# A change to a kernel

A Trainium2 kernel in raw Bass. Each change is traced through the code before it is run; then its result is given, and at the end why.

## The inputs

From the reference program:

~~~python
D_MODEL = 1024
BATCH = 1
SEQ = 256
DEPTH = 2
MEM_LEN = 256
HEAD_DIM = 64
ROPE_THETA = 10000.0
NORM_EPS = 1e-6
BLOCK = 128
SWA_HEADS = 8
SWA_KV_HEADS = 2
SWA_WINDOW = 128
MLA_HEADS = 8
MLA_Q_RANK = 384
MLA_KV_RANK = 256
MLA_NOPE_DIM = 64
MLA_ROPE_DIM = 32
MLA_V_DIM = 64
A_Q = SWA_HEADS * HEAD_DIM
A_KV = SWA_KV_HEADS * HEAD_DIM
EVEN_IN = A_Q + 2 * A_KV + MLA_Q_RANK + MLA_KV_RANK + MLA_ROPE_DIM
EVEN_SPLITS = [A_Q, A_Q + A_KV, A_Q + 2 * A_KV, A_Q + 2 * A_KV + MLA_Q_RANK,
               A_Q + 2 * A_KV + MLA_Q_RANK + MLA_KV_RANK]
EVEN_OUT = SWA_HEADS * HEAD_DIM + MLA_HEADS * MLA_V_DIM
DIL_HEADS = D_MODEL // HEAD_DIM
DIL_PATTERNS = ((128, 1), (512, 4), (2048, 16))
X_HEADS = 4
X_HEAD_DIM = 128
FFN_HIDDEN = -(-8 * D_MODEL // (3 * 256)) * 256
GRID_W = 64
CTX_LEN = 256
EPS = 1e-6
POOL_WINDOWS = (2, 4, 8, 16)
POOL_GROUPS = 4
POOL_GROUP_DIM = D_MODEL // 16
POOL_WIDTH = POOL_GROUPS * POOL_GROUP_DIM
SGU_CHUNK = 128
SGU_HEADS = 4
NA_KH = 8
def setup_inputs(seed=0):
    out = dict(first_inputs(seed))
    for name, value in second_inputs(seed + 1).items():
        if name != "x":
            out[name + "_2"] = value
    return out
def setup_inputs(seed=0):
    import zlib
    import numpy as np
    out = dict(_drawn_inputs(seed))
    spreads = {}
    factors = {'l0_mix_norm': 8.0,
     'l0_sinks': 7.463,
     'l0_q_norm': 8.0,
     'l0_kv_norm': 8.0,
     'l0_x_norm': 8.0,
     'l0_mem_norm': 8.0,
     'l0_ffn_norm': 6.231,
     'l1_mix_norm': 8.0,
     'l1_x_norm': 8.0,
     'l1_mem_norm': 8.0,
     'l1_ffn_norm': 6.571,
     'ctx_2': 21.48,
     'pool_scale_2': 2.708,
     'na_rpb_2': 7.528,
     'c_ctx_2': 8.0}
    for name, (base, spread) in spreads.items():
        noise = np.random.default_rng([zlib.crc32(name.encode()), seed]).standard_normal(out[name].shape)
        drawn = base * np.exp(spread * noise) if base else spread * noise
        out[name] = jnp.asarray(drawn.astype(out[name].dtype))
    for name, factor in factors.items():
        out[name] = (out[name] * factor).astype(out[name].dtype)
    return out
~~~

## The kernel

This version passes the check below. Parts that the changes do not touch are left out, as marked.

~~~python
from contextlib import ExitStack
import numpy as np
import concourse.bass as bass
from concourse import mybir
F32 = mybir.dt.float32
F32R = mybir.dt.float32r
I32 = mybir.dt.int32
ACT = mybir.ActivationFunctionType
ALU = mybir.AluOpType
AX = mybir.AxisListType
P = 128
D = 1024
KD = D // P
S = 256
NB = S // P
NEG = -1.0e30
EPS = 1e-6
SWA_H, MLA_H, DIL_H, X_H, NA_H = 8, 8, 16, 4, 8
FFN1 = 2816
FFN2 = 4096
BANK = 512
SLOT = 2048
NRAW = 2
# ... lines 24 to 35 stand in the diff
         ("final_g_2", 8)]
VEC_B = [("c_2", 8), ("c_ctx_2", 8), ("b_mod_2", 96), ("pool_scale_2", 4)]
def vec_columns():
    col = {}
    for base, vecs in ((0, VEC_A), (128, VEC_B)):
        at = base
        for name, rows in vecs:
            col[name] = at
            at += rows
        assert at - base <= 128
    return col
def constants():
    c = np.zeros((P, NCONST), np.float32)
    def put(name, a):
        lo, hi = CONST_COLS[name]
        c[:, lo:hi] = a
    put("ident", np.eye(P))
    put("ones", 1.0)
    rot64 = np.zeros((P, P))
    for h in range(2):
        for j in range(32):
            rot64[h * 64 + j, h * 64 + 32 + j] = -1.0
            rot64[h * 64 + 32 + j, h * 64 + j] = 1.0
    put("rot64", rot64.T)
    rot_mla = np.zeros((P, P))
    for j in range(16):
        rot_mla[64 + j, 80 + j] = -1.0
        rot_mla[80 + j, 64 + j] = 1.0
    put("rot_mla", rot_mla.T)
    rot_axial = np.zeros((P, P))
    for j in range(64):
        rot_axial[2 * j, 2 * j + 1] = -1.0
        rot_axial[2 * j + 1, 2 * j] = 1.0
    put("rot_axial", rot_axial.T)
# ... lines 70 to 72 left out
    put("window", np.tile(np.where(inside, 0.0, NEG), (2, 4)))
# ... lines 74 to 79 left out
    put("cos_axial", np.cos(ang))
    put("sin_axial", np.sin(ang))
    inv32 = (np.float32(10000.0) ** (-np.arange(0, 64, 2, dtype=np.float32) / np.float32(64))).astype(np.float32)
    put("freq64", np.tile(inv32, 4)[:, None])
# ... lines 84 to 86 left out
    put("freq_mla", f)
    spread = np.zeros((P, 4, P))
# ... lines 89 to 92 left out
def masks():
# ... lines 94 to 98 left out
    for window, dil in ((128, 1), (512, 4), (2048, 16)):
# ... lines 100 to 112 left out
def build(nc, A, out):
    vcol = vec_columns()
    ctx = ExitStack()
    with ctx:
        def sb(name, shape, dt=F32):
            return ctx.enter_context(nc.sbuf_tensor(name, shape, dt))
        def sem(name):
            return ctx.enter_context(nc.semaphore(name))
        XC = sb("resid", [P, KD, 2 * S])
        AT = sb("normed", [P, 2, KD, 2 * S], F32R)
# ... lines 123 to 126 left out
        WK = sb("work", [P, 6400])
        BIAS = sb("bias", [P, NB, NA_H, S])
        MASK = sb("mask", [P, 3 * BANK])
        CST = sb("cst", [P, NCONST])
        ROPE = sb("rope", [P, 4, S])
        SM = sb("scores", [P, 4, BANK])
        RSTD = sb("rstd", [P, 2 * S])
        PT = sb("probs_t", [P, 2, 2, BANK])
        VEC = sb("vec", [P, 256])
# ... lines 136 to 138 left out
        SINK = sb("sink", [P, 2, SWA_H])
        STAT = sb("stat", [P, 6, 8])
        EPSC = sb("eps", [P, 1])
        BN = sb("bn", [P, 4, 10])
        PSACC = [ctx.enter_context(nc.psum_tensor(f"acc{i}", [P, BANK], F32)) for i in range(4)]
# ... lines 144 to 146 left out
        SCRATCH = VEC[:, 117:128]
        SKEW = nc.dram_tensor("skew", [2, 120, 64, 127], F32, kind="Internal").ap()
        def const(name, rows=P):
            lo, hi = CONST_COLS[name]
            return CST[0:rows, lo:hi]
        ident, ones = const("ident"), const("ones")
# ... lines 153 to 162 left out
        TMP = view(PT, 2 * BANK, (2, BANK))
# ... lines 164 to 174 left out
        at_pair = Pair(AT[:, 0], AT[:, 1])
        nat = [wk(2048 * i, NB, D) for i in range(3)]
        raw_vec = wk(6144, 2, P)
        memt = view(BIAS, 2048, (KD, S))
# ... lines 179 to 193 left out
        sq1 = wk(4352, KD, S)
        sq_x = view(BIAS, 0, (KD, S))
# ... lines 196 to 217 left out
        def part(src, base, n, at=0):
# ... lines 219 to 316 left out
        for at, i in enumerate(landing):
# ... lines 318 to 321 left out
        none = bass.AP(tensor=SILC[:].tensor, offset=31, ap=[[KD * 32, P], [0, S]])
        def two_blocks(q, k, mask, v, dst, dv, h, sink=None, past=False):
            lo = 64 * (h % 2) if dv == 64 else 0
            masks = [none, none] if mask is None else [mask[:, 0:P] if past else mask[:, 0:S], mask[:, S:2 * S]]
            rows = [(0, 0, P if past else S, masks[0]), (1, S, S, masks[1])]
# ... lines 327 to 332 left out
            return dict(scores=[(q[:, 0:P], k[:, 0:P] if past else k, 0), (q[:, P:S], k, S)], rows=rows, nq=2,
                        turns=turns, sums=sums, at=(lo, dv, 0), sink=sink, first=P if past else S,
                        dst=dst if dv == P or h % 2 == 1 else None)
        causal, swa, dil = (MASK[:, BANK * i:BANK * (i + 1)] for i in range(3))
        swa_tasks = [two_blocks(halves(q_t(4, S), h, 0, S), swa_k[64 * (h % 2):64 * (h % 2) + 64, h // 4, :],
                                swa, [va[:, b, 64 * (h // 4):64 * (h // 4) + 64] for b in range(NB)],
                                ot.tiles(h // 2, h // 2 + 1), 64, h, sink=h, past=True) for h in range(SWA_H)]
# ... lines 340 to 348 left out
        def na_tasks(l):
            T = 2 * S if l == 0 else S
            q, k = q_t(4, T), k_t(4, 2 * S)
            def one_block(h, b):
                qb = halves(q, h, P * b, P * b + P)
                return dict(scores=[(qb, halves(k, h, S * i, S * i + S), S * i) for i in range(2)],
                            rows=[(0, S, S, none), (0, 0, S, BIAS[:, b, h, :])], nq=1,
# ... lines 356 to 365 left out
        def lots_before(tasks):
            return [sum(t["dst"] is not None for t in tasks[:i]) for i in range(len(tasks) + 1)]
        out_banks = {}
        def out_bank(first, lot):
            return out_banks[first][lot % len(out_banks[first])]
        def prob_slots(tasks):
# ... lines 372 to 377 stand in the diff
        w_full = [sem(f"w_full{i}") for i in range(NRAW)]
        w_high = sem("w_high_done")
        w_low = sem("w_low_done")
        w_free = sem("w_free")
        rows_copied = sem("rows_copied")
        cols_full = sem("cols_full")
        cols_free = sem("cols_free")
        acc_full = sem("acc_full")
        acc_free = [sem(f"acc_free{i}") for i in range(4)]
# ... lines 387 to 390 left out
        sq_done = sem("sq_done")
# ... lines 392 to 433 left out
        def table(t, row):
            def f(like):
                a = t(row)
                return bass.AP(tensor=a.tensor, offset=a.offset + like.start_partition() * a.ap[0][0],
                               ap=[[a.ap[0][0], like.shape[0]], [0, like.shape[1]], [1, S]])
            return f
        sin64, cos64, sin_mla, cos_mla = (table(lambda i: ROPE[:, i, :], i) for i in range(4))
        sin_axial, cos_axial = table(const, "sin_axial"), table(const, "cos_axial")
        swa_raw = [q_t(4, S)[:, 2 * i:2 * i + 2, :] for i in range(2)] + [swa_k]
# ... lines 443 to 446 left out
            per = BANK // T
            return [dst.tiles(k, min(k + per, nt)) for k in range(0, nt, per)]
        def lead_chunks(dst):
            return [dst.tiles(0, 1), dst.tiles(1, 2)] + [dst.tiles(k, k + 2) for k in range(2, KD, 2)]
        def norm_chunks(T):
# ... lines 452 to 458 stand in the diff
                  "pair": 0, "rope": 0, "spread": 0}
            mm = nc.tensor.matmul
            waited = [0]
            def go():
                fence(pe, st)
            def take(kt, n, base=0):
# ... lines 465 to 469 left out
                return view(WH, SLOT * (s % NSPLIT), (SLOT,)), view(WL, SLOT * (s % NSPLIT), (SLOT,))
# ... lines 471 to 474 left out
            def bank():
                g = st["acc"]
                st["acc"] += 1
                if g >= 4:
                    pe.wait_ge(acc_free[g % 4], g // 4)
# ... lines 480 to 484 left out
            def product(dst, triples):
                n = len(triples)
                for i, ((lh, ll), (rh, rl)) in enumerate(triples):
# ... lines 488 to 491 left out
            def arriving(groups, ready):
                kt = len(groups[0][0][1])
                for k in range(kt):
                    need(ready(k))
                    for outs in groups:
                        for j, (dst, triples) in enumerate(outs):
# ... lines 498 to 503 left out
            def groups_of(groups, ready):
                if ready is None:
# ... lines 506 to 529 left out
            def project(n, src, T=S, ready=None, m=2, kt=KD):
                for i in range(n):
                    turned(grid(take(kt, m * P), kt, m * P), [P * j for j in range(m)], src, kt, T,
                           ready=ready if i == 0 else None)
                    used()
# ... lines 535 to 571 left out
            def mean_square(sq, nt, T):
                b, w = bank(), T // 4
                for k in range(nt):
                    st["sq"] += 1
                    pe.wait_ge(sq_done, st["sq"])
                    for j in range(4):
                        ins = mm(b[32 * j:32 * j + 32, 0:w], ones[:, 0:32], sq[:, k, w * j:w * j + w],
                                 start=k == 0, stop=k == nt - 1)
                ins.then_inc(acc_full, 1)
            def spread(T, at=0):
                w, sel = T // 4, const("spread")
                st["spread"] += 1
                pe.wait_ge(root_done, st["spread"])
# ... lines 585 to 588 left out
            def copied(g):
                pe.wait_ge(acc_free[g % 4], g // 4 + 1)
# ... lines 591 to 601 left out
            def attention(tasks, mods=0, lead=None, tail=None, keys=None, ropes=None, late=None):
# ... lines 603 to 642 left out
                pe.wait_ge(rope_done, turned_by if ropes is None else ropes)
# ... lines 644 to 646 left out
                cols, rows, spare = (PSACC[(st["acc"] + i) % 4] for i in (1, 2, 3))
                out_banks[first] = [PSO, spare, rows, PSS[0]] if pairs == 2 else [PSO, spare]
                part = None
                for j in range(pairs + 2):
# ... lines 651 to 664 left out
                    if j == pairs + 1 and tail is not None:
# ... lines 666 to 670 left out
                    if 0 < j <= mods:
                        modulate((rows, rows), cols)
                all_columns()
                if part is not None:
# ... lines 675 to 701 left out
            def turn_in(src):
                for j in range(4):
                    b = bank()
                    for i in range(2):
                        for t in range(NB):
                            ins = nc.tensor.transpose(b[:, (2 * i + t) * P:(2 * i + t + 1) * P],
                                                      src[:, t, P * (2 * j + i):P * (2 * j + i + 1)], ident)
                    ins.then_inc(acc_full, 1)
            def by_head_tile(n):
                base = st["store"] - n
                return lambda k: base + k + 1
            pe.wait_ge(first_in, 16 * FIRST)
            b = bank()
            nc.tensor.transpose(b[:, 0:117], raw_vec[0:117, 0, :], ident[0:117, 0:117])
            nc.tensor.transpose(b[:, 128:244], raw_vec[0:116, 1, :], ident[0:116, 0:116]).then_inc(acc_full, 1)
# ... lines 717 to 727 stand in the diff
                    spread(S)
                ready = by_tile(S)
# ... lines 730 to 739 stand in the diff
                        c = slice(P * t, P * t + P)
                        product(b[:, c], [((AT[:, 0, k, c], AT[:, 1, k, c]), (wh[:, k, 0:P], wl[:, k, 0:P]))
                                          for k in range(KD)])
                    product(b[0:96, S:2 * S], [((wh[:, k, 64:160], wl[:, k, 64:160]),
                                                (AT[:, 0, k, 0:S], AT[:, 1, k, 0:S])) for k in range(KD)])\
                        .then_inc(acc_full, 1)
                    used()
                    project(1, at_pair)
                    project(1, at_pair, m=1)
                    project(1, at_pair)
# ... lines 750 to 755 stand in the diff
                    need(st["store"])
                    turned(grid(take(3, 576), 3, 576), [96 * h for h in range(6)], cqn, 3, S, M=96)
                    used()
                    turned(grid(take(3, 192), 3, 192), [0, 96], cqn, 3, S, M=96)
                    used()
                    heads = lambda x, k: x[:, k, :].rearrange("p (h d) -> p h d", h=8)[:, :, 64:128]
                    def mla_lead():
                        wh, wl = w = grid(take(2, 1024), 2, 1024)
                        turned(w, [P * h for h in range(8)], ckvn, 2, S)
                        rotate(mla_raw, const("rot_mla"), "mla", st["acc"] - 5)
# ... lines 766 to 772 left out
                    attention(swa_tasks + mla_tasks, MODS, lead=mla_lead, tail=heads_product, late=SWA_H // 2)
                else:
                    for i in range(9):
                        if i < 8:
                            project(1, at_pair, ready=ready if i == 0 else None)
                        else:
                            values(1)
                        if i:
                            rotate(dil_raw[i - 1:i], const("rot64"), "dil", st["acc"] - 2 - (i > 1))
                    values(2)
                    attention(dil_tasks, MODS, lead=lambda: values(1), tail=heads_product)
                pe.wait_ge(cols_free, st["pair"])
                project(3, ot)
                project(1, at_pair.tokens(S, 2 * S))
                mean_square(sq1, KD, S)
                project(1, at_pair.tokens(S, 2 * S))
                spread(S)
                values(1, blocks=(2, 3))
                project(2, at_pair, ready=by_tile(S))
                attention(x_tasks, lead=lambda: values(1, blocks=(2, 3)), keys=st["acc"] - 2)
                project(2, ot, m=4, kt=4, ready=by_head_tile(4))
                mean_square(sq1, KD, S)
                spread(S)
# ... lines 796 to 798 left out
                for kind, c in ffn_turns:
                    tiles = FFN_CHUNKS[c][1]
                    if kind == "in":
                        project(tiles, at_pair, ready=ready)
# ... lines 803 to 811 left out
            for l in range(2):
# ... lines 813 to 835 left out
                for s in range(T // S):
                    g0 = st["acc"] - T // S
                    pe.wait_ge(acc_free[g0 % 4], g0 // 4 + 1)
# ... lines 839 to 923 left out
        def _(pool):
            st = {"phase": 0, "rot": 0, "task": 0, "acc": 0}
            go = lambda: fence(pool, st)
            nc.gpsimd.memset(EPSC[:], EPS).then_inc(pad_zero, 1)
            nc.gpsimd.memset(SILC[:], 0.0).then_inc(pad_zero, 1)
            def skew():
# ... lines 930 to 932 left out
                for l in range(2):
                    pool.dma_start(lines[:, l, 48:79],
                                   A["na_rpb_2"][l].rearrange("h r c -> (h r) c")).then_inc(skew_w, 16)
                pool.wait_ge(skew_w, 32)
                for i in range(16):
                    pool.wait_ge(w_low, ffn_split[0] + 2 * i)
                    l, j = i // 8, i % 8
                    src = bass.AP(tensor=WK[:].tensor, offset=127 * l, ap=[[6400, 120], [0, 8], [1, 127]])
                    pool.dma_start(SKEW[l][:, 8 * j:8 * j + 8, :], src).then_inc(skew_w, 16)
            def rope(raw, cosv, name):
                for g, r in zip(rotated[name], raw):
                    pool.wait_ge(acc_full, g + 1)
                    nc.gpsimd.tensor_tensor(r, r, cosv(r), ALU.mult).then_inc(rot_done, 1)
                    st["rot"] += 1
                    pool.wait_ge(rot_done, st["rot"])
            def attention(tasks, lead=None):
                slots, first = prob_slots(tasks), st["task"]
                for n, t in enumerate(tasks):
                    if n == 2 and lead is not None:
                        lead()
                    pool.wait_ge(inv_done, first + n + 1)
                    p = slots[n % len(slots)][:, 0:t["first"]]
                    nc.gpsimd.tensor_scalar(p, p, STAT[:, n % len(slots), 6:7], None, ALU.mult).then_inc(p_done, 1)
                st["task"] += len(tasks)
            def bias(l):
                if l == 0:
                    pool.wait_ge(skew_w, 16 * 18)
                for r in range(4):
                    for i in range(4):
                        src = bass.AP(tensor=SKEW.tensor, offset=(l * 120 + i + 7 - r) * 64 * 127 + 63,
                                      ap=[[126, 64], [15 * 64 * 127, NA_H], [1, 64]])
                        dst = BIAS[64 * (r % 2):64 * (r % 2) + 64, r // 2, :, 64 * i:64 * i + 64]
                        pool.dma_start(dst, src).then_inc(bias_in, 16)
                pool.wait_ge(bias_in, 16 * 16 * (l + 1))
                win = const("window")
                every = bass.AP(tensor=win.tensor, offset=win.offset, ap=[list(win.ap[0]), [0, NB * NA_H], [1, S]])
                flat = view(BIAS, 0, (NB * NA_H, S))
                nc.gpsimd.tensor_tensor(flat, flat, every, ALU.add).then_inc(bias_done, 1)
            rope(swa_raw, cos64, "swa")
            attention(swa_tasks + mla_tasks, lead=lambda: rope(mla_raw, cos_mla, "mla"))
# ... lines 973 to 978 left out
            for l in range(2):
# ... lines 980 to 983 left out
                rope(na_raw(2 * S if l == 0 else S), cos_axial, f"na{l}")
                attention(na_tasks(l))
            go()
        @block.scalar
        def _(act):
            st = {"phase": 0, "chain": 0, "acc": 0, "task": 0, "sig": 0, "split": 0, "store": 0, "res": [], "lot": 0,
# ... lines 990 to 1004 stand in the diff
                st["acc"] += 1
                act.wait_ge(acc_full, g + 1)
                return PSACC[g % 4], acc_free[g % 4]
            def split(n=1):
                for _ in range(n):
                    s = st["split"]
                    if s >= len(split_ids):
                        return
                    st["split"] += 1
                    u = split_ids[s]
                    act.wait_ge(w_full[slot_of[u]], landed[u])
                    if s >= NSPLIT:
                        act.wait_ge(*split_free[s - NSPLIT])
                    nw = order[u][1]
                    nc.scalar.activation(WH[:, s % NSPLIT, 0:nw], RAW[:, slot_of[u], 0:nw], ACT.Copy)\
                        .then_inc(w_high, 1)
            def copy_out(dst, src=lambda b: b[:, 0:BANK], scale=1.0):
                b, free = bank()
                nc.scalar.activation(dst, src(b), ACT.Copy, scale=scale).then_inc(free, 1)
            def residual(n):
                st["res"] = list(range(st["acc"], st["acc"] + n))
                st["acc"] += n
            def squares(src, sq, nt, T, res=False):
                nc.scalar.activation(SCRATCH[:, st["roots"] % 11:st["roots"] % 11 + 1], EPSC[:], ACT.Sqrt)
                st["roots"] += 1
                for k in range(nt):
                    if res:
                        g = st["res"][k * len(st["res"]) // nt]
                        act.wait_ge(acc_free[g % 4], g // 4 + 1)
                    nc.scalar.activation(sq[:, k, 0:T], src[:, k, 0:T], ACT.Square).then_inc(sq_done, 1)
            def residual_squares(units, sq, T):
                nc.scalar.activation(SCRATCH[:, st["roots"] % 11:st["roots"] % 11 + 1], EPSC[:], ACT.Sqrt)
                st["roots"] += 1
                n = KD * T // BANK
                for u in range(units):
                    if u < units - 1:
                        split()
                    for i in range(n * u // units, n * (u + 1) // units):
                        g = st["acc"] + i
                        act.wait_ge(acc_free[g % 4], g // 4 + 1)
                        for k in range(KD * i // n, KD * (i + 1) // n):
                            nc.scalar.activation(sq[:, k, 0:T], XC[:, k, 0:T], ACT.Square).then_inc(sq_done, 1)
                st["acc"] += n
            def root(nt, T, at=0):
                b, free = bank()
                w = T // 4
                nc.scalar.activation(RSTD[:, at:at + w], b[:, 0:w], ACT.Sqrt, scale=1.0 / (nt * P),
                                     bias=EPSC[:]).then_inc(free, 1)
            def tmp_like(i, d):
                return view(PT, BANK * (2 + i % 2), tuple(d.shape[1:]))
            def highs(dsts, ready=None):
                for d in dsts:
                    i = st["store"]
                    st["store"] += 1
                    if ready is None:
                        st["val"] = st.get("val", 0) + 1
                        act.wait_ge(val_done, st["val"])
                    else:
                        act.wait_ge(*ready)
                    nc.scalar.activation(d.high, tmp_like(i, d.high), ACT.Copy).then_inc(high_done, 1)
# ... lines 1065 to 1081 left out
            shape2 = shape(2)
            def attention(tasks, mods=0, lead=None):
                first, pairs = st["task"], len(tasks) // 2
                rows = st["pair"]
                lots, slots = lots_before(tasks), prob_slots(tasks)
                def exps(n):
                    t = tasks[n]
                    act.wait_ge(max_done, first + n + 1)
                    stat = STAT[:, n % len(slots), :]
# ... lines 1091 to 1095 left out
                    if t["sink"] is not None:
                        ins = nc.scalar.activation(stat[:, 2:4], stat[:, 0:2], ACT.Exp,
                                                   bias=SINK[:, 0, t["sink"]:t["sink"] + 1])
# ... lines 1099 to 1106 left out
                def output(n):
                    d = tasks[n]["dst"]
                    if d is not None:
# ... lines 1110 to 1113 left out
                for j in range(pairs + 2):
                    for e in range(2):
# ... lines 1116 to 1119 left out
                        if mods and e == 0:
                            modulation_rows(rows + min(max(j - 1, 0), mods) // 2)
                    if j == 0 and lead is not None:
                        lead()
# ... lines 1124 to 1129 left out
                    p = st["pair"]
                    st["pair"] += 1
                    act.wait_ge(w_free, 2 * p + 2)
                    nc.scalar.activation(RSTD[:], pair_bank[p][:], ACT.Copy).then_inc(rows_copied, 1)
            def turned_in(dst):
                st["res"] = list(range(st["acc"], st["acc"] + 4))
# ... lines 1136 to 1154 stand in the diff
                    split()
                    highs(norm_chunks(S))
# ... lines 1157 to 1172 stand in the diff
                    split()
                    copy_out(ckv, shape2)
                    split()
                    c = vcol["c_2"]
                    nc.scalar.activation(SILC[:, :, 0:2].rearrange("p k s -> p s k"),
                                         VEC[:, c:c + 16].rearrange("p (s k) -> p s k", s=2), ACT.Silu)
                    act.wait_ge(angles, 1)
                    nc.scalar.activation(ROPE[:], ROPE[:], ACT.Sin)
                    act.drain().then_inc(chain["act"], 1)
                    act.wait_ge(chain["act"], 1)
                    squares(cq, sq_cq, 3, S)
                    squares(ckv, sq_ckv, 2, S)
# ... lines 1185 to 1187 left out
                    highs(chunks(cqn, 3, S) + chunks(ckvn, 2, S))
                    for i in range(3):
                        copy_out(mq[0:96, 2 * i:2 * i + 2, :], lambda b: shape2(b)[0:96], 96 ** -0.5)
                    split()
                    copy_out(mq[0:96, 6:8, :], lambda b: shape2(b)[0:96], 96 ** -0.5)
                    split()
                    def mla_lead():
                        for i in range(4):
                            copy_out(mk[0:64, 2 * i:2 * i + 2, :], lambda b: shape2(b)[0:64])
                        st["acc"] += 5
                        for i in range(NB):
                            copy_out(mv[:, i, :])
                        split()
                    attention(swa_tasks + mla_tasks, MODS, lead=mla_lead)
                else:
                    act.wait_ge(skew_w, 16 * 18)
                    for i, dst in enumerate(dil_raw):
                        copy_out(dst, shape2, 64 ** -0.5 if i < 4 else 1.0)
                        split()
                        st["acc"] += i > 0
                    def v_lead(i):
                        copy_out(v_dil[:, :, S * i:S * i + S], shape2)
# ... lines 1210 to 1213 left out
                    attention(dil_tasks, MODS, lead=lambda: v_lead(3))
                residual(1)
                split()
                first = st["res"]
                residual(3)
                split(3)
                st["res"] = first + st["res"]
                squares(XC, sq1, KD, S, res=True)
                copy_out(k_t(4, S)[:, 0:2, :], shape2)
# ... lines 1223 to 1241 left out
                for kind, c in ffn_turns:
                    tiles = FFN_CHUNKS[c][1]
                    if kind == "in":
                        for m in range(0, tiles, 2):
# ... lines 1246 to 1249 left out
                            nc.scalar.activation(SM[:, i % 2, :], b[:], ACT.Silu).then_inc(free, 1)
# ... lines 1251 to 1263 left out
            for l in range(2):
# ... lines 1265 to 1271 left out
                act.dma_start(raw_sgu, A["sgu_w_2"][l].rearrange("h p q -> p h q")).then_inc(sgu_in, 16)
                act.wait_ge(pad_zero, 4 + l)
                for g in range(4):
                    lo = 64 * (g % 2)
                    act.dma_start(wpool[lo:lo + 64, g // 2, lo:lo + 64], A["w_pool_2"][l, g]).then_inc(b2_in, 16)
                act.dma_start(sgu_b, A["sgu_b_2"][l:l + 1].rearrange("o h p -> o (h p)")).then_inc(b2_in, 16)
                act.dma_start(pool_a, A["pool_m"].rearrange("p (b g t) -> p b g t", b=NB, g=4)).then_inc(b2_in, 16)
# ... lines 1279 to 1287 left out
                nc.scalar.activation(BN[:, 0:nb, 8], BN[:, 0:nb, 7], ACT.Sqrt, bias=EPSC[:]).then_inc(ln_root, 1)
# ... lines 1289 to 1318 left out
                for b3 in range(3):
                    for m in range(KD):
                        b, free = bank()
                        i = st["sig"]
                        if b3 or m >= 2:
                            g = st["acc"] - 1 - 3
                            act.wait_ge(acc_free[g % 4], g // 4 + 1)
                        nc.scalar.activation(SM[:, i % 2, 0:T], b[:, 0:T], ACT.Sigmoid).then_inc(free, 1)
# ... lines 1327 to 1336 left out
                for kind, c in ffn2_turns(T):
                    if kind == "in":
                        for m in range(0, tiles, 2):
# ... lines 1340 to 1342 left out
                            for n in banks(2, T):
# ... lines 1344 to 1347 left out
                                nc.scalar.activation(SM[:, i % 2, :], b[:], ACT.Relu).then_inc(relu_done, 1)
# ... lines 1349 to 1374 left out
        def _(dve):
# ... lines 1376 to 1381 left out
            def link(ins):
                st["chain"] += 1
                ins.then_inc(chain["dve"], 1)
                dve.wait_ge(chain["dve"], st["chain"])
            def bank():
# ... lines 1387 to 1389 left out
                return PSACC[g % 4], acc_free[g % 4]
            def own(free):
                dve.wait_ge(free, (st["acc"] - 1) // 4 + 1)
            def split(n=1):
                for _ in range(n):
                    s = st["split"]
                    if s >= len(split_ids):
                        return
                    st["split"] += 1
                    u = split_ids[s]
                    dve.wait_ge(w_high, s + 1)
                    nw = order[u][1]
                    V.tensor_tensor(WL[:, s % NSPLIT, 0:nw], RAW[:, slot_of[u], 0:nw],
                                    WH[:, s % NSPLIT, 0:nw].bitcast(F32), ALU.subtract).then_inc(w_low, 1)
                    raw_free[u] = (w_low, s + 1)
            def tmp_like(i, d):
                return view(PT, BANK * (2 + i % 2), tuple(d.shape[1:]))
            def low():
# ... lines 1408 to 1410 left out
                if shifts is None:
                    ins = V.tensor_tensor(d.low, t, high, ALU.subtract)
                else:
                    for j, c, shift in shifts:
                        ins = V.scalar_tensor_tensor(d.low[:, j, c], t[:, j, c], shift, high[:, j, c], ALU.add,
# ... lines 1416 to 1428 left out
            def rstd(T, at=0):
                g = st["acc"]
                st["acc"] += 1
                dve.wait_ge(acc_free[g % 4], g // 4 + 1)
                w = T // 4
# ... lines 1434 to 1443 stand in the diff
                    i = room()
                    t = tmp_like(i, d.high)
                    for j in range(d.high.shape[1]):
                        ins = V.scalar_tensor_tensor(t[:, j, :], src[:, k, 0:T], VEC[:, gain + k:gain + k + 1],
                                                     PST[:, at:at + T], ALU.mult, ALU.mult)
                        k += 1
                    ins.then_inc(val_done, 1)
                    pending.append((i, d, None))
                flush()
            def plain_norm(src, dst, gain=None, at=0):
                rstd(S, at)
                for k in range(KD):
                    if gain is None:
                        ins = V.tensor_tensor(dst[:, k, :], src[:, k, 0:S], PST[:, at:at + S], ALU.mult)
                    else:
                        ins = V.scalar_tensor_tensor(dst[:, k, :], src[:, k, 0:S], VEC[:, gain + k:gain + k + 1],
                                                     PST[:, at:at + S], ALU.mult, ALU.mult)
                link(ins)
            def mod_gain(l, which):
                gcol = vcol[f"norm{which + 1}_g_2"] + 8 * l
                m = 48 * l + 24 * which + 8
                for s in range(2):
                    link(V.scalar_tensor_tensor(MGAIN[:, which, :, s], MODC[:, m:m + 8, s], 1.0,
                                                VEC[:, gcol:gcol + 8], ALU.add, ALU.mult))
            def mod_norm(l, which, T):
                rstd(T)
                k = 0
                for d in norm_chunks(T):
# ... lines 1472 to 1474 left out
                    for kk, j, s in parts:
                        c = slice(S * s, S * s + S)
                        ins = V.scalar_tensor_tensor(t[:, j, c], XC[:, kk, c], MGAIN[:, which, kk, s:s + 1],
                                                     PST[:, c], ALU.mult, ALU.mult)
# ... lines 1479 to 1483 left out
            def memory(l, lo=0, hi=4):
                gain = vcol[f"l{l}_mem_norm"]
                for n, d in list(enumerate(mem_chunks()))[lo:hi]:
                    i = room()
                    t = tmp_like(i, d.high)
                    for j in range(2):
                        k = 2 * n + j
                        ins = V.tensor_scalar(t[:, j, :], memn[:, k, :], VEC[:, gain + k:gain + k + 1], None, ALU.mult)
                    ins.then_inc(val_done, 1)
                    pending.append((i, d, None))
                flush()
# ... lines 1495 to 1507 left out
            def rope(raw, sinv, wide=None):
# ... lines 1509 to 1513 left out
                for i, r in enumerate(raw):
# ... lines 1515 to 1519 left out
                    V.tensor_tensor(tmp, rot, sinv(r), ALU.mult).then_inc(free, 1)
# ... lines 1521 to 1529 left out
            def residual_bank(m, gate, T):
# ... lines 1531 to 1535 left out
                else:
                    for j, k in enumerate(m):
                        for s in range(T // S):
                            c = slice(S * s, S * s + S)
                            ins = V.scalar_tensor_tensor(XC[:, k, c], b[:, T * j + S * s:T * j + S * s + S],
# ... lines 1541 to 1543 left out
            def attention(tasks, mods=0, lead=None):
# ... lines 1545 to 1552 left out
                def maxima(j):
# ... lines 1554 to 1557 left out
                    if tasks[a]["nq"] == 1:
# ... lines 1559 to 1561 left out
                        for n in (a, a + 1):
                            dve.wait_ge(chain["dve"], st["chain"] - a - 1 + n)
                            fold(n, 1, STAT[:, n % len(slots), 2:3], 0).then_inc(max_done, 1)
                    else:
                        for n in (a, a + 1):
                            h = tasks[n]["sink"]
                            low = BIG if h is None else SINK[:, 1, h:h + 1]
                            fold(n, 0, low, 0)
                            fold(n, 1, low, 1).then_inc(max_done, 1)
                def inverse(n):
                    i, t = first + n, tasks[n]
                    dve.wait_ge(exp_done, i + 1)
                    stat = STAT[:, n % len(slots), :]
                    sm = stat[:, 4:4 + t["nq"]]
                    if t["sink"] is not None:
                        link(V.tensor_tensor(sm, sm, stat[:, 2:4], ALU.add))
# ... lines 1578 to 1580 left out
                    V.tensor_scalar(p, p, stat[:, c:c + 1], None, ALU.mult).then_inc(p_done_dve, 1)
                def output(n):
                    d = tasks[n]["dst"]
                    if d is not None:
# ... lines 1585 to 1592 left out
                if lead is not None:
                    lead()
# ... lines 1595 to 1602 left out
                        split()
                    if mods:
                        modulation(done + (mods if j >= mods + 3 else min(j - 3, mods - 2)) // 2)
                    for e in range(2):
                        if j > 2:
                            output(2 * j - 6 + e)
# ... lines 1609 to 1621 stand in the diff
                link(V.tensor_scalar(ang, posf, f, None, ALU.mult))
                link(V.tensor_scalar(turns, ang, float(1 / (2 * np.pi)), quarter, ALU.mult, ALU.add))
                link(V.tensor_scalar(turns, turns, MAGIC, None, ALU.add))
                link(V.tensor_scalar(turns, turns, MAGIC, None, ALU.subtract))
                for c in (C1, C2, C3):
                    link(V.scalar_tensor_tensor(ang, turns, -c, ang, ALU.mult, ALU.add))
# ... lines 1628 to 1650 stand in the diff
                    norm(ckv, chunks(ckvn, 2, S), S, vcol["l0_kv_norm"], at=S)
                    rope(swa_raw, sin64)
                    st["acc"] += 8
                    split()
                    attention(swa_tasks + mla_tasks, MODS,
                              lead=lambda: rope(mla_raw, sin_mla, wide=mk[64:96, :, :]))
# ... lines 1657 to 1671 left out
                norm(XC, norm_chunks(S), S, vcol[f"l{l}_x_norm"], halfway=split)
# ... lines 1673 to 1680 left out
                norm(XC, norm_chunks(S), S, vcol[f"l{l}_ffn_norm"])
                split()
                for kind, c in ffn_turns:
                    tiles = FFN_CHUNKS[c][1]
                    if kind == "in":
                        for m in range(0, tiles, 2):
# ... lines 1687 to 1689 left out
                            dve.wait_ge(acc_free[g % 4], g // 4 + 1)
# ... lines 1691 to 1693 left out
                            V.tensor_tensor(TMP[:, i % 2, :], SM[:, st["sig"] % 2, :], b[:], ALU.mult).then_inc(free, 1)
# ... lines 1695 to 1706 left out
            for l in range(2):
# ... lines 1708 to 1713 left out
                dve.wait_ge(acc_free[g % 4], g // 4 + 1)
# ... lines 1715 to 1720 left out
                for b in range(nb):
                    V.tensor_scalar(vs[:, b, :], vs[:, b, :], BN[:, b, 6:7], BN[:, b, 8:9], ALU.subtract,
                                    ALU.mult).then_inc(ln_done, 1)
# ... lines 1724 to 1726 left out
                for s in range(T // S):
# ... lines 1728 to 1731 left out
                    V.tensor_scalar(t[:, 1, :], b[:, S:2 * S], VEC[:, ps + 1:ps + 2], None, ALU.mult).then_inc(free, 1)
                    pending.append((i, pot(T).tokens(S * s, S * s + S), None))
                for s in range(T // S):
# ... lines 1735 to 1737 left out
                    V.tensor_tensor(TMP[:, i % 2, :].rearrange("p (a n) -> p a n", a=2),
                                    b[:, 0:BANK].rearrange("p (a n) -> p a n", a=2),
                                    u_t(T)[:, :, c], ALU.mult).then_inc(free, 1)
# ... lines 1741 to 1752 left out
                for b3 in range(3):
                    for m in range(KD):
                        g = st["acc"]
                        st["acc"] += 1
                        dve.wait_ge(acc_free[g % 4], g // 4 + 1)
# ... lines 1758 to 1762 left out
                        V.tensor_tensor(tmp if b3 else y, SM[:, i % 2, 0:T], b[:, 0:T], ALU.mult).then_inc(free, 1)
                        if b3:
                            own(free)
                            link(V.tensor_tensor(y, y, tmp, ALU.add))
                        split()
                k = 0
                for d in norm_chunks(T):
# ... lines 1770 to 1784 left out
                for kind, c in ffn2_turns(T):
# ... lines 1786 to 1788 left out
                    if kind == "in":
                        for m in range(0, tiles, 2):
# ... lines 1791 to 1793 left out
                            for n in banks(2, T):
# ... lines 1795 to 1798 left out
                                V.tensor_tensor(TMP[:, i % 2, :], SM[:, st["sig"] % 2, :], b[:], ALU.mult)\
# ... lines 1800 to 1811 left out
                                split()
                if l == 0:
                    modulation(len(mod_units) // 2)
            plain_norm(XC, out_t, vcol["final_g_2"])
            go()
# ... lines 1817 to 1823 stand in the diff
                    kt = src.shape[1]
                    slot = RAW[:, at % NRAW, base:base + kt * n].rearrange("p (k n) -> p k n", k=kt)
                    sp.dma_start(slot[:, :, col:col + src.shape[2]], src).then_inc(w_full[at % NRAW], 16)
_DIRECT = ["x", "mem", "positions", "l0_w_in", "l0_sinks", "l0_w_uq", "l0_w_ukv", "l0_w_out", "l0_w_xq", "l0_w_xkv",
           "l0_w_xo", "l0_w_gate", "l0_w_up", "l0_w_down", "l1_w_qkv", "l1_w_out", "l1_w_xq", "l1_w_xkv", "l1_w_xo",
           "l1_w_gate", "l1_w_up", "l1_w_down", "ctx_2", "w_mod_2", "w_in_2", "w_pool_2", "sgu_w_2", "sgu_b_2",
           "na_rpb_2", "w_pool_out_2", "w_sgu_out_2", "w_attn_out_2", "w_o_2", "w_ff1_2", "w_ff2_2"]
def kernel(**inputs):
# ... lines 1832 to 1837 left out
    host["consts"], host["masks"], host["pool_m"] = constants(), masks(), pool_matrices()
# ... lines 1839 to 1846 left out
~~~

## The check

Each version is built for the chip and then run in the instruction-level simulator with its race detector on. The run must end, and the outputs must be finite and agree with the reference within bounds. A version can fail by a data race, a semaphore race, a deadlock, NaN or inf, wrong values, a read of memory that it has not written, or a refusal by the build. The simulator fills memory that was never written with NaN and refuses most reads of bytes that still belong to an earlier tile. The race detector takes semaphore waits and drains, with what follows from them, as order. Queue order serves between TensorE's matmuls and transposes, except in the row-tile case below; on another engine it does not order a compute instruction's write after an earlier compute instruction's read, whatever the distance. It also counts as data races, when nothing orders them, two engines on one PSUM bank and 32-partition quadrant, reads included; two matmuls from different row tiles of one tiling mode into one bank and quadrant; and two Pool instructions in which different Q7 cores both read or both write the same 16 partitions, the cores being counted from each operand's start partition. A wait on an engine's compute instruction covers its earlier compute instructions. Most reads of SBUF or PSUM bytes last written under another tensor's name are refused, padding included.

## Change 1, to the kernel above

~~~diff
--- before.py
+++ after.py
@@ -24,12 +24,13 @@
 NSPLIT = 2
 CONST_COLS = {}
 _at = 0
-for _name, _width in (("ident", 128), ("ones", 128), ("rot64", 128), ("rot_mla", 128), ("rot_axial", 128),
-                      ("window", 256), ("cos_axial", 256), ("sin_axial", 256), ("freq64", 1), ("freq_mla", 1),
-                      ("spread", 512)):
+for _name, _width in (("ident", 128), ("ones", 128), ("spread", 512), ("rot64", 128), ("rot_mla", 128),
+                      ("rot_axial", 128), ("window", 256), ("cos_axial", 256), ("sin_axial", 256), ("freq64", 1),
+                      ("freq_mla", 1)):
     CONST_COLS[_name] = (_at, _at + _width)
     _at += _width
 NCONST = _at
+NFIRST = CONST_COLS["rot64"][0]
 VEC_A = [("l0_mix_norm", 8), ("l0_x_norm", 8), ("l0_mem_norm", 8), ("l0_ffn_norm", 8),
          ("l1_mix_norm", 8), ("l1_x_norm", 8), ("l1_mem_norm", 8), ("l1_ffn_norm", 8),
          ("final_norm", 8), ("l0_q_norm", 3), ("l0_kv_norm", 2), ("norm1_g_2", 16), ("norm2_g_2", 16),
@@ -372,6 +373,7 @@
             wide = [MASK[:, 0:BANK], MASK[:, BANK:2 * BANK]] if tasks[0]["nq"] == 1 else []
             return [SM[:, i, :] for i in range(4)] + wide
         first_in = sem("first_in")
+        const_in = sem("const_in")
         x_in, mem_in, ctx_in = sem("x_in"), sem("mem_in"), sem("ctx_in")
         masks_in = sem("masks_in")
         angles = sem("angles")
@@ -452,7 +454,7 @@
             return lead_chunks(at_pair.tokens(0, S)) if T == S else chunks(at_pair.tokens(0, T), KD, T)
         def mem_chunks():
             return chunks(at_pair.tokens(S, 2 * S), KD, S)
-        FIRST = 4
+        FIRST = 3
         @block.tensor
         def _(pe):
             st = {"phase": 0, "acc": 0, "unit": 0, "split": 0, "task": 0, "sq": 0, "freed": 0, "store": 0,
@@ -717,11 +719,7 @@
             pe.wait_ge(x_in, 16)
             turn_in(nat[0])
             mean_square(sq_x, KD, S)
-            pe.wait_ge(mem_in, 16)
-            turn_in(nat[1])
             spread(S)
-            pe.wait_ge(ctx_in, 16)
-            turn_in(nat[2])
             for l in range(2):
                 if l:
                     mean_square(sq1, KD, S)
@@ -730,10 +728,14 @@
                 st["store"] += 4
                 if l == 0:
                     project(1, at_pair, ready=ready)
-                    mean_square(sq1, KD, S)
+                    pe.wait_ge(mem_in, 16)
+                    turn_in(nat[1])
+                    project(1, at_pair)
+                    mean_square(sq_x, KD, S)
                     project(1, at_pair)
                     spread(S, at=S)
-                    project(1, at_pair)
+                    pe.wait_ge(ctx_in, 16)
+                    turn_in(nat[2])
                     wh, wl = w = grid(take(8, 160), 8, 160)
                     b = bank()
                     for t in range(NB):
@@ -750,6 +752,7 @@
                     mean_square(sq_cq, 3, S)
                     mean_square(sq_ckv, 2, S)
                     spread(S)
+                    pe.wait_ge(const_in, 32)
                     rotate(swa_raw, const("rot64"), "swa", st["acc"] - 1)
                     spread(S, at=S)
                     st["store"] += 3
@@ -990,15 +993,11 @@
                   "pair": 0, "roots": 0}
             go = lambda: fence(act, st)
             for done, src, dst in (
-                    (first_in, bass.AP(tensor=A["positions"].tensor, offset=0, ap=[[0, P], [1, S]]),
-                     TMP[:, 0, 0:S].bitcast(I32)),
+                    (first_in, A["consts"][:, 0:NFIRST], CST[:, 0:NFIRST]),
                     (first_in, A["vec_a"], raw_vec[0:117, 0, :]), (first_in, A["vec_b"], raw_vec[0:116, 1, :]),
-                    (first_in, A["consts"], CST[:]), (x_in, A["x"][0].rearrange("(b p) d -> p b d", p=P), nat[0]),
-                    (mem_in, A["mem"][0].rearrange("(b p) d -> p b d", p=P), nat[1]),
-                    (ctx_in, A["ctx_2"][0].rearrange("(b p) d -> p b d", p=P), nat[2]),
-                    (masks_in, A["masks"], MASK[:]),
-                    (masks_in, bass.AP(tensor=A["l0_sinks"].tensor, offset=0, ap=[[0, P], [1, SWA_H]]),
-                     SINK[:, 0, :])):
+                    (const_in, bass.AP(tensor=A["positions"].tensor, offset=0, ap=[[0, P], [1, S]]),
+                     SM[:, 2, 0:S].bitcast(I32)),
+                    (const_in, A["consts"][:, NFIRST:NCONST], CST[:, NFIRST:NCONST])):
                 act.dma_start(dst, src).then_inc(done, 16)
             def bank():
                 g = st["acc"]
@@ -1136,19 +1135,15 @@
                 for j in range(4):
                     copy_out(dst[:, 2 * j:2 * j + 2, :], shape2)
             act.wait_ge(pad_zero, 2)
+            nc.scalar.activation(SCRATCH[:, 0:1], EPSC[:], ACT.Sqrt)
             b, free = bank()
             nc.scalar.activation(VEC[:, 0:117], b[:, 0:117], ACT.Copy)
             nc.scalar.activation(VEC[:, 128:244], b[:, 128:244], ACT.Copy).then_inc(free, 1)
             turned_in(XC[:, :, 0:S])
-            squares(XC, sq_x, KD, S, res=True)
             root(KD, S)
-            split(NSPLIT)
-            turned_in(memt)
-            mem_banks = st["res"]
+            split()
             highs(norm_chunks(S))
-            turned_in(XC[:, :, S:2 * S])
-            st["res"] = mem_banks
-            squares(memt, sq1, KD, S, res=True)
+            split()
             for l in range(2):
                 if l:
                     root(KD, S)
@@ -1157,16 +1152,21 @@
                     highs(mem_chunks())
                 if l == 0:
                     copy_out(swa_raw[0], shape2, 64 ** -0.5)
+                    turned_in(memt)
+                    split()
+                    squares(memt, sq_x, KD, S)
+                    copy_out(swa_raw[1], shape2, 64 ** -0.5)
                     split()
                     root(KD, S, at=S)
-                    for i, dst in enumerate(swa_raw[1:]):
-                        copy_out(dst, shape2, 1.0 if i else 64 ** -0.5)
-                        split()
-                        highs(mem_chunks()[2 * i:2 * i + 2])
+                    copy_out(swa_raw[2], shape2)
+                    split()
+                    turned_in(XC[:, :, S:2 * S])
+                    highs(mem_chunks()[0:2])
                     b, free = bank()
                     nc.scalar.activation(va, b[:, 0:S].rearrange("p (a n) -> p a n", a=2), ACT.Copy)
                     nc.scalar.activation(kr[:, 0, :], b[64:96, S:2 * S], ACT.Copy).then_inc(free, 1)
                     split()
+                    highs(mem_chunks()[2:4])
                     copy_out(cq[:, 0:2, :], shape2)
                     split()
                     copy_out(cq[:, 2, :], lambda b: b[:, 0:S])
@@ -1434,10 +1434,12 @@
                 V.reciprocal(RSTD[:, at:at + w], RSTD[:, at:at + w]).then_inc(root_done, 1)
                 st["spread"] += 1
                 dve.wait_ge(spread_done, st["spread"])
-            def norm(src, dsts, T, gain, at=0, halfway=None):
+            def norm(src, dsts, T, gain, at=0, halfway=None, lead=None):
                 rstd(T, at)
                 k = 0
                 for n, d in enumerate(dsts):
+                    if lead is not None and n == 2:
+                        lead()
                     if halfway is not None and 2 * n == len(dsts) + 1:
                         flush()
                         halfway()
@@ -1609,13 +1611,14 @@
                 if mods:
                     modulation(done + mods // 2)
                 st["task"] += len(tasks)
-            dve.wait_ge(first_in, 16 * FIRST)
             posf, turns = SM[:, 1, 0:S], SM[:, 1, S:2 * S]
-            link(V.tensor_copy(posf, TMP[:, 0, 0:S].bitcast(I32)))
             C1, C2 = 6.28125, 0.0019350051879882812
             C3 = float(2 * np.pi - C1 - C2)
             MAGIC = 12582912.0
-            for i in range(4):
+            def angle(i):
+                if i == 0:
+                    dve.wait_ge(const_in, 32)
+                    link(V.tensor_copy(posf, SM[:, 2, 0:S].bitcast(I32)))
                 f = const("freq64" if i < 2 else "freq_mla")
                 ang = ROPE[:, i, :]
                 quarter = 0.25 if i % 2 else 0.0
@@ -1628,23 +1631,36 @@
                 if i % 2:
                     link(V.tensor_scalar(ang, ang, float(np.pi / 2), None, ALU.add))
                 link(V.tensor_scalar(ang, ang, 3.1415925, -3.1415925, ALU.min, ALU.max))
-            V.tensor_copy(STAT[:, 0, 0:1], ROPE[:, 0, 0:1]).then_inc(angles, 1)
-            st["acc"] += 5
-            split(NSPLIT)
+                if i == 3:
+                    V.tensor_copy(STAT[:, 0, 0:1], ROPE[:, 0, 0:1]).then_inc(angles, 1)
+            st["acc"] += 1
+            for k in range(KD):
+                g = st["acc"] + k // 2
+                dve.wait_ge(acc_free[g % 4], g // 4 + 1)
+                V.tensor_tensor(sq_x[:, k, :], XC[:, k, 0:S], XC[:, k, 0:S], ALU.mult).then_inc(sq_done, 1)
+            st["acc"] += 4
             for l in range(2):
-                norm(XC, norm_chunks(S), S, vcol[f"l{l}_mix_norm"])
+                norm(XC, norm_chunks(S), S, vcol[f"l{l}_mix_norm"], lead=None if l else split)
                 if l:
                     split()
                     memory(1)
                 if l == 0:
-                    st["acc"] += 8 + 1
-                    split()
+                    split()
+                    angle(0)
+                    split()
+                    angle(1)
+                    split()
+                    st["acc"] += 6
                     plain_norm(memt, memn, at=S)
-                    for i in range(2):
-                        split()
-                        memory(0, 2 * i, 2 * i + 2)
-                    split(4)
-                    st["acc"] += 6
+                    split()
+                    memory(0, 0, 2)
+                    split()
+                    memory(0, 2, 4)
+                    angle(2)
+                    split()
+                    angle(3)
+                    split(2)
+                    st["acc"] += 9
                     dve.wait_ge(masks_in, 32)
                     V.tensor_scalar(SINK[:, 1, :], SINK[:, 0, :], -1.0, None, ALU.mult)
                     norm(cq, chunks(cqn, 3, S), S, vcol["l0_q_norm"])
@@ -1817,7 +1833,16 @@
             assert st["split"] == len(split_ids)
         @block.sync
         def _(sp):
+            def rows(name):
+                return A[name][0].rearrange("(b p) d -> p b d", p=P)
+            sp.dma_start(nat[0], rows("x")).then_inc(x_in, 16)
             for at, i in enumerate(landing):
+                if at == NRAW:
+                    sp.dma_start(nat[1], rows("mem")).then_inc(mem_in, 16)
+                    sp.dma_start(nat[2], rows("ctx_2")).then_inc(ctx_in, 16)
+                    sp.dma_start(MASK[:], A["masks"]).then_inc(masks_in, 16)
+                    sp.dma_start(SINK[:, 0, :], bass.AP(tensor=A["l0_sinks"].tensor, offset=0, ap=[[0, P], [1, SWA_H]]))\
+                        .then_inc(masks_in, 16)
                 if at >= NRAW:
                     sp.wait_ge(*raw_free[landing[at - NRAW]])
                 for base, n, col, src in order[i][2]:
~~~

### Trace

1. Hunks in diff order.
 - `CONST_COLS`: "spread" moves up to columns 256–767; `NFIRST` = 128+128+512 = 768.
 - New semaphore `const_in`.
 - `FIRST` goes from 4 to 3.
 - PE: `turn_in(nat[1])`, `turn_in(nat[2])` and the mem `mean_square` move among the first three projections; the mem squares now come from `sq_x`, not `sq1`; a `const_in` wait precedes `rotate(swa_raw, …)`.
 - ACT DMA list: five transfers remain, and positions go to `SM[:, 2, 0:S]`.
 - ACT: added Sqrt on `SCRATCH[:, 0:1]`; x squares removed; splits, `turned_in`, `squares` and mem highs reordered.
 - DVE: `norm` gains `lead`; angles become `angle(i)` calls; x squares are made on DVE.
 - SP: loads x, mem, ctx, masks and sinks.

2. Constants. `put` and `const` both go through `CONST_COLS`, so the reorder is consistent. PE waits `first_in` for 16*3 = 48: consts head, vec_a, vec_b. That covers ident, ones and spread. rot64 is read only after `pe.wait_ge(const_in, 32)`. The freq columns on DVE follow the wait in `angle(0)`. Pool first reads a late constant, `window`, after its rope waits on `acc_full`, which PE raises after its own `const_in` wait. Every printed reader has an order.

3. Bank numbers on PE: g0 vectors; 1–4 x; 5 mean square; 6 project; 7–10 mem; 11 project; 12 mean square; 13 project; 14–17 ctx; 18 va/kr; 19, 20, 21 projections; 22, 23 the cq and ckv mean squares. ACT takes 0, 1–4, root 5, copy 6, 7–10, 11, root 12, 13, 14–17, 18, 19, 20, 21. DVE: 1, squares wait on 1–4, `+= 4` gives 5, rstd 5, `+= 6` gives 12, rstd 12 then 13, `+= 9` gives 22. All three agree, and 22 matches the count before the change.

4. Splits. ACT: s0 before the norm highs, s1 after, s2 after mem's `turned_in`, s3 after copy 11, s4 after copy 13, s5 after g18, s6 after 19, s7 after 20, s8 after 21. DVE: s0 in `lead`, s1, s2, s3 around `angle(0)` and `angle(1)`, s4 and s5 around the first `memory`, s6 after `angle(2)`, then two more: s7, s8. Nine on both. Could they block each other? DVE's s2 needs `w_high` 3, which needs PE's first project (s0, norm lows flushed) and the mem turn, neither waiting on DVE further. DVE's s5 needs ACT past g18, where PE needs s3, already done. DVE's s8 needs ACT past g21, where PE needs s6. SP issues the mem/ctx loads at `at == NRAW`, before its first `raw_free` wait. No cycle appears.

5. `sq_done` now has two incrementers. DVE makes 1–8; ACT makes 9–16 only after `root(KD, S)` waited on `acc_full` 6, raised by PE after it saw 8. The same chain orders ACT's rewrite of `sq_x` after PE's reads of it. No mixing.

6. DVE x squares: for k = 0, 3, 7 the banks are 1, 2, 4, with waits `acc_free[1] >= 1`, `acc_free[2] >= 1`, `acc_free[0] >= 2`. Those are the ACT copies that wrote XC. Closed by `dve.wait_ge(acc_free[g % 4], g // 4 + 1)`. Two SBUF inputs at the same partition start are legal.

7. Added `SCRATCH[:, 0:1]` Sqrt and the later one in `squares` with roots = 0 write the same column. Is that second write ordered? Root's wait on `acc_full` 6 follows PE, which follows DVE's squares, which followed ACT's XC copies, issued after the first Sqrt. Ordered. EPSC is read after `pad_zero` 2.

8. PST: `spread(S, at=S)` writes the bank whose first half DVE reads in `norm`. PE waits on the second `root_done`, raised by DVE after those reads. Closed.

9. Positions in `SM[:, 2]`: same tensor name, int32 view on both sides, read after `const_in` 32. posf and turns accesses end in `link`. Later SM writers come in attention.

10. WK overlap: swa_raw chunks are now written while nat[2] (columns 4096–6143) is still unread. The addresses of `q_t` and `swa_k` are left out; nothing can be concluded. Moving mem squares from `sq1` (4352–6399) to `sq_x` avoids nat[2]. `memt` is BIAS 2048–4095 and `sq_x` 0–2047, so they are disjoint.

11. ACT mem squares. Before, `st["res"] = mem_banks` then `squares(memt, sq1, KD, S, res=True)` waited, per k, on `acc_free` of the bank whose own ACT copy wrote `memt`. Now the sequence is `turned_in(memt)`, `split()`, `squares(memt, sq_x, KD, S)`, and `res` defaults to False, so the `act.wait_ge(acc_free…)` branch does not run. ACT writes memt tiles 0–1 at g7, 2–3 at g8, 4–5 at g9, 6–7 at g10, and then the Square for k = 0 reads tile 0.

12. Does anything between cover those writes? The split is s2: it waits `w_full` (a weight DMA, held only by `w_low` 1) and `split_free[0]`, the release of unit 0, which PE gives after project g6. PE's turn of mem waits at most `acc_free[2] >= 2` (g6) for g10. None of these descends from ACT's copies g7–10. The Sqrt in `squares` carries no wait. The only wait after g10's copy is s2's, so tiles 0–7 are all read with no semaphore back to their writers.

13. Does ACT queue order serve instead? The Trainium skill's PSUM page calls the ScalarE queue strict FIFO, which is issue order, and the VectorE page reports stale same-engine reads without a semaphore, a ScalarE accumulator output used as the next op's scale among them. At least five ACT instructions stand between writer and reader here, and that page says one intervening DVE op cured the DVE case, so stale values are unlikely. The check, however, takes waits and drains as order and grants queue order to TensorE. The passing code put a wait or a drain before every printed `squares` (`res=True`, or `act.drain()` before cq), even with many instructions between. The suspicion stands.

14. The remaining moved read, `plain_norm(memt, memn, at=S)`, waits on `acc_free` of g12, downstream of everything. Highs for mem use store order 5–6 then 7–8 on both engines. Fine.

15. Weighing: banks, splits, semaphore values and constants agree. One fault is met on every schedule: ACT's Square reads `memt` unordered after ACT's own copies. The forecast is a data race reported there. The remaining doubt is whether the detector takes same-engine distance as order for a read after a write.

Verdict before the run: it fails with a data race (chance of passing: 24 in 100).

### Result

The version failed with a data race.

~~~text
RaceCondition: Single-core race (core 0)
READ(bias) without proper synchronization with prior op WRITE(bias) which is Activation instruction #22, but this READ is only synchronized with Activation instructions through #21.
Prior Instruction I-15238 : ACT Activation wait:S[acc_full]>=8 out=[dt.float32@bias_set+2048:[[4096, 128], [1, 512]]] in=[dt.float32@acc3_set:[[512, 128], [1, 512]], 0, 1, 0] func=ActivationFunctionType.Copy  update:S[acc_free3]++1
Current Instruction I-15249 : ACT Activation out=[dt.float32@bias_set:[[4096, 128], [1, 256]]] in=[dt.float32@bias_set+2048:[[4096, 128], [1, 256]], 0, 1, 0] func=ActivationFunctionType.Square  update:S[sq_done]++1
~~~

## Trying a fix

Steps 11 and 12 found it: write I-15238 is the g7 copy (`acc_full` 8, `acc_free3`) into `memt` at BIAS 2048, and read I-15249 is the first mem Square. A repair supplies the `acc_free` waits for g7 to g10, which `turned_in` leaves in `st["res"]`.

~~~diff
--- before.py
+++ after.py
@@ -1155,5 +1155,5 @@
                     turned_in(memt)
                     split()
-                    squares(memt, sq_x, KD, S)
+                    squares(memt, sq_x, KD, S, res=True)
                     copy_out(swa_raw[1], shape2, 64 ** -0.5)
                     split()
~~~

`split()` leaves `st["res"]` at g7 to g10, so tiles 0–1 wait for `acc_free[3]` at 2 and the later pairs for banks 0, 1 and 2 at 3. ACT's earlier copies supply those counts, so no deadlock or change of bank numbering follows. The remaining risk is a hidden overlap: `memn` and `swa_raw` are now written while nat[2] may still be unread, and their addresses are left out. A pass is likely. Chance of passing: 86 in 100.

The patched version passed the check.

The run confirms that `res=True` ends the reported race and that no second fault showed; the patched version was not run on a chip. The patch cures the fault: each Square follows the counted completion of the copy behind it. It gives up no hunk, only the chance for ACT to issue these Squares before its copies finish. A drain after `turned_in(memt)`, with a wait on it, would be another place (not run).

## Why change 1 failed

The rule, from the check's text and the message, is that on ScalarE only waits and drains, with what follows from them, order an earlier write before a later read; queue order does not. Before the change, `st["res"] = mem_banks` and `res=True` supplied that order for each mem Square.

On a chip harm is unlikely (not run). The Trainium skill's VectorE page reports stale same-engine reads between consecutive instructions, removed by one intervening DVE op; here five ACT instructions intervene. The page does not guarantee that distance for ScalarE.

The trace in hindsight. The forecast was right, and steps 11 to 13 decided it. Recounted, and holding: bank 10's turn waits `acc_free[2]` at 2 (step 12); five instructions stand between the pair, namely three copies, the split and the Sqrt (step 13). Step 1 misplaces `turn_in(nat[2])`: it comes after the third projection, as step 3 lists it. The result settles the doubt in step 15: distance on ACT is not taken as order. On `swa_raw`, step 10 rested on left-out addresses and concluded nothing; the patched version's pass finds no race there in the simulator.

To carry over. When a call is moved and loses an optional argument that issued waits, as `res=True` did here, check that some wait or drain, or what follows from one, still orders its accesses after the earlier accesses that they conflict with, those of the same engine included; among compute instructions, only between TensorE's matmuls and transposes, except in the row-tile case that the check names, does queue order serve.
